# A change to a kernel

A Trainium2 kernel in raw Bass. Each change is traced through the code before it is run; then its result is given, and at the end why.

## The inputs

From the reference program:

~~~python
D_MODEL = 1024
BATCH = 1
SEQ = 512
DEPTH = 1
ROPE_THETA = 500000.0
EPS = 1e-6
Q_BLOCK = 128
NEG = -1e30
MLA_HEADS = 8
MLA_NOPE = 64
MLA_ROPE = 32
MLA_QK = MLA_NOPE + MLA_ROPE
MLA_V = 64
MLA_Q_LORA = 768
MLA_KV_LORA = 256
NSA_HEADS = 8
NSA_KV_GROUPS = 2
NSA_REP = NSA_HEADS // NSA_KV_GROUPS
NSA_HEAD = 64
NSA_ROT = NSA_HEAD // 4
CMP_LEN = 32
CMP_STRIDE = 16
CMP_HIDDEN = 256
SEL_LEN = 64
SEL_TOP = 8
SEL_Q_BLOCK = 64
WINDOW = 256
N_NSA_BRANCH = 3
FORCE_BONUS = 1e4
KV_W = NSA_KV_GROUPS * NSA_HEAD
N_BRANCH = 2
D_FF = -(-8 * D_MODEL // (3 * 256)) * 256
N_MOD = 6
IN_SIZES = (MLA_Q_LORA, MLA_KV_LORA, MLA_ROPE, NSA_HEADS * NSA_HEAD,
            KV_W, KV_W, KV_W, KV_W, KV_W, KV_W,
            NSA_HEADS * N_NSA_BRANCH, D_MODEL, D_MODEL)
D_IN = sum(IN_SIZES)
DEPTH_2 = 2
HEAD_DIM = 64
N_HEADS = D_MODEL // HEAD_DIM
N_HEADS_A = N_HEADS // 4
N_HEADS_B = N_HEADS // 4
N_HEADS_C = N_HEADS - N_HEADS_A - N_HEADS_B
WIDTH_A = N_HEADS_A * HEAD_DIM
def setup_inputs(seed=0):
    out = dict(first_inputs(seed))
    for name, value in second_inputs(seed + 1).items():
        if name != "x":
            out[name + "_2"] = value
    return out
def setup_inputs(seed=0):
    import zlib
    import numpy as np
    out = dict(_drawn_inputs(seed))
    spreads = {}
    factors = {'norm1_gain': 8.0,
     'mla_q_a_gain': 8.0,
     'mla_kv_a_gain': 8.0,
     'mla_q_gain': 8.0,
     'mla_k_gain': 8.0,
     'nsa_q_gain': 8.0,
     'nsa_kc_gain': 8.0,
     'nsa_ks_gain': 8.0,
     'nsa_kw_gain': 8.0,
     'cmp_pos_k': 8.0,
     'cmp_w1_k': 3.048,
     'cmp_w2_k': 3.172,
     'cmp_pos_v': 4.097,
     'norm2_gain': 7.092,
     'g_mix_2': 2.992,
     'lambda_k1_2': 4.108,
     'lambda_q2_2': 2.84,
     'g_diff_2': 42.848,
     'g_ffn_2': 7.945,
     'conv_b_2': 15.498,
     'g_final_2': 22.924}
    for name, (base, spread) in spreads.items():
        noise = np.random.default_rng([zlib.crc32(name.encode()), seed]).standard_normal(out[name].shape)
        drawn = base * np.exp(spread * noise) if base else spread * noise
        out[name] = __import__('jax').numpy.asarray(drawn.astype(out[name].dtype))
    for name, factor in factors.items():
        out[name] = (out[name] * factor).astype(out[name].dtype)
    return out
~~~

## The kernel

This version passes the check below. Parts that the changes do not touch are left out, as marked.

~~~python
import math
from contextlib import ExitStack
import numpy as np
import concourse.bass as bass
from concourse import mybir
D_MODEL, SEQ = 1024, 512
P = 128
KD = D_MODEL // P
TT = SEQ // P
LAYERS = 2
MLA_HEADS, MLA_NOPE, MLA_ROPE, MLA_V = 8, 64, 32, 64
MLA_QK = MLA_NOPE + MLA_ROPE
# ... lines 13 to 21 left out
D_FF = 2816
FB = D_FF // P
SLAB, PIECE = 2048, 512
# ... lines 25 to 33 left out
N_UP, N_DOWN, N_IN2 = D_FF // 128, FB // 2, 12
# ... lines 35 to 55 left out
        self.slot = [j % RING for j in range(total - 4)] + [4, 5, 6, 7]
        self.before, held = [], {}
        for j, slot in enumerate(self.slot):
            self.before.append(held.get(slot))
            held[slot] = j
        self.after = {before: j for j, before in enumerate(self.before) if before is not None}
# ... lines 62 to 72 left out
PAIRS, PLAIN, IN_HALVED = 8, 6, 4
# ... lines 74 to 87 left out
        self.first = (PLAIN + PAIRS) * layer
        self.split_parts = FB * (1 + layer)
        self.whole_hi = self.up + PLAIN - HALVED - 1 - layer - 10 * (1 + layer)
        self.parts = KD * 4 + 4 + (KD + 4) * layer
        self.slot = self.up % 2
# ... lines 93 to 105 left out
COUNTS = [PairCounts(layer) for layer in range(LAYERS)]
IN_ORDER = ("M1", "M2", "M4", "M5", "M6", "M3", "M7")
FORM = {"M4": 3, "M5": 2, "M6": 0, "M7": 1}
class InputCounts:
    def __init__(self, layer):
        self.layer = layer
        self.base = COUNTS[layer].up - N_IN2 - N_WOUT
        self.slot = self.base % 2
# ... lines 114 to 156 left out
def build(nc, xT_d, slabs_d, ada_d, c_d, cols_d, rows_d, consts_d, strips_d, pos_d, cpos_d,
# ... lines 158 to 162 left out
    with ctx:
# ... lines 164 to 167 left out
        xT = sb("xT", [P, KD, SEQ])
        raw = sb("raw", [P, 2, SLAB])
        w_hi = sb("w_hi", [P, 2, SLAB], f32r)
        w_lo = sb("w_lo", [P, 2, SLAB], f32r)
# ... lines 172 to 181 left out
        small = sb("small", [P, 64])
# ... lines 183 to 256 left out
        t3 = at("t3", 49152, [P, KD + 1, SEQ])
# ... lines 258 to 266 left out
        b_hi = at("b_hi", 77824, [P, FB, SEQ], f32r)
        b_lo = at("b_lo", 32768, [P, FB, SEQ], f32r)
# ... lines 269 to 277 left out
        t4 = at("t4", 81920, [P, KD + 1, SEQ])
# ... lines 279 to 287 left out
        ys_hi = [at(f"ys_hi{i}", 81920 + 8192 * i, [P, 4, 256], f32r) for i in range(4)]
        ys_lo = [at(f"ys_lo{i}", 86016 + 8192 * i, [P, 4, 256], f32r) for i in range(4)]
# ... lines 290 to 299 left out
        PS = ctx.enter_context(nc.psum_tensor("PS", [P, 8, 512], f32))
# ... lines 301 to 312 left out
        def col(name, i=0, n=1):
            a = COLS[name][0]
            return cols[:, a + i:a + i + n]
# ... lines 316 to 318 left out
        ident, mean_w = const("ident"), const("mean")
# ... lines 320 to 322 left out
        eps_c = small[:, 0:1]
# ... lines 324 to 333 left out
        hi_done, slab_split, slab_used = sem("hi_done"), sem("slab_split"), sem("slab_used")
# ... lines 335 to 338 left out
        x_ready, sq_ready, mean_ready, root_ready = sem("x_ready"), sem("sq_ready"), sem("mean_ready"), sem("root_ready")
        pair_ready, squares_folded = sem("pair_ready"), sem("squares_folded")
        part_ready, part_hi, part_low = sem("part_ready"), sem("part_hi"), sem("part_low")
        banks_drained, bank_done, bank_free = sem("banks_drained"), sem("bank_done"), sem("bank_free")
# ... lines 343 to 384 left out
        gates_silu, pair_done, b_hi_ready, b_low_ready = (sem("gates_silu"), sem("pair_done"), sem("b_hi_ready"),
                                                          sem("b_low_ready"))
        in_formed, xt_sum, xt_pool, xt_hi = sem("in_formed"), sem("xt_sum"), sem("xt_pool"), sem("xt_hi")
# ... lines 388 to 449 left out
        def _(sp):
# ... lines 451 to 484 left out
            def some_ada(o, part, home, first=None, ks=range(KD)):
                for k in ks:
                    if o + k >= 2:
                        sp.wait_ge(ada_used, o + k - 1)
                    if first and k < 2:
                        sp.wait_ge(*first)
# ... lines 491 to 518 left out
            first = KD * (4 + LAYERS) + 4 + 4 * LAYERS
            for k in range(0, KD, 2):
                sp.wait_ge(part_ready, first + k + 2)
                sp.dma_start(out_d[:, k:k + 2, :], t3[:, k:k + 2, :]).then_inc(stored, 16)
            sp.wait_ge(stored, 16 * KD // 2)
        @block.gpsimd
        def _(pool):
# ... lines 526 to 531 left out
            def split(slot, n, nth, first=False, piece=SLAB, size=SLAB):
                pool.wait_ge(slab_loaded[slot], 16 * nth + 16)
                if not first:
                    pool.wait_ge(slab_used, n - 1)
# ... lines 536 to 551 left out
            def layer_low(layer, ct):
                b11, b12, b21, b22 = (t3[:, k:k + 4, q:q + 256] for k in (0, 4) for q in (0, 256))
                x1, x2, x3, x4 = x_sums
# ... lines 555 to 561 left out
                pool.wait_ge(part_ready, ct.parts + KD)
                nc.gpsimd.tensor_tensor(x1[:], b12, b11, ALU.subtract).then_inc(part_ready, 1)
                pool.drain()
                nc.gpsimd.tensor_tensor(x2[:], b22, x1[:], ALU.subtract).then_inc(part_ready, 1)
                whole_low(ct.up + 4)
                nc.gpsimd.tensor_tensor(x3[:], b22, b12, ALU.subtract).then_inc(part_ready, 1)
                pool.drain()
                nc.gpsimd.tensor_tensor(x4[:], b21, x2[:], ALU.subtract).then_inc(part_ready, 1)
                whole_low(ct.up + 5)
                for n in range(PAIRS):
# ... lines 572 to 575 left out
                    nc.gpsimd.tensor_tensor(w_lo[:, v, 0:1024], raw[:, v, 0:1024], w_hi[:, v, 0:1024].bitcast(f32),
                                            ALU.subtract)
                    low(n, "M7").then_inc(op_pool_low, 1)
# ... lines 579 to 585 left out
                for a, b in ((0, 512), (512, 1024), (1024, 1536), (1536, 2048)):
                    pool.wait_ge(op_hi, ct.highs + 7 * PAIRS + (1 if b < 2048 else 2))
                    last = nc.gpsimd.tensor_tensor(w_lo[:, g, a:b], raw[:, g, a:b], w_hi[:, g, a:b].bitcast(f32),
# ... lines 589 to 593 left out
            def input_low(ct):
                def low(n, what):
                    pool.wait_ge(op_hi, ct.high(n, what))
                    return nc.gpsimd.tensor_tensor(in_ring(w_lo, ct, n, what), in_operand(ct, what),
                                                   in_ring(w_hi, ct, n, what).bitcast(f32), ALU.subtract)
                x3 = in_sums[FORM["M7"]]
                pool.wait_ge(in_formed, KD * (ct.layer + 1))
                nc.gpsimd.tensor_tensor(x3[:], in_form[:, 4:8, 256:512], in_form[:, 0:4, 256:512], ALU.subtract
                                        ).then_inc(xt_pool, 1)
                def release(n):
                    pool.wait_ge(w_summed, ct.sums + 4 * n + 4)
                    pool.drain().then_inc(slab_split, 1)
                for n in range(IN_HALVED):
                    low(n, "M1").then_inc(op_pool_low, 1)
# ... lines 608 to 621 stand in the diff
                    for half in (0, 1):
                        c = slice(1024 * half, 1024 * half + 1024)
                        pool.wait_ge(op_hi, ct.highs + 7 * IN_HALVED + 2 * s + half + 1)
                        last = nc.gpsimd.tensor_tensor(w_lo[:, slot, c], raw[:, slot, c], w_hi[:, slot, c].bitcast(f32),
# ... lines 626 to 629 left out
            def halved_low():
                for j, (what, n) in enumerate(PRODUCTS.order):
                    name = OPERAND[what]
                    if name in ("S1", "S4"):
                        continue
# ... lines 635 to 637 left out
                    nc.gpsimd.tensor_tensor(ring_slot(w_lo, j), operand(j), ring_slot(w_hi, j).bitcast(f32), ALU.subtract
                                            ).then_inc(slab_split if name == "A22" else op_pool_low, 1)
                own.skipped += HALVED + 1
            def split_first(n):
                pool.wait_ge(slab_loaded[n], 16)
                cuts = [slice(a, a + PIECE) for a in range(0, SLAB, PIECE)]
                def low(j):
                    pool.wait_ge(piece_hi, 4 * n + j + 1)
                    nc.gpsimd.tensor_tensor(w_lo[:, n, cuts[j]], raw[:, n, cuts[j]], w_hi[:, n, cuts[j]].bitcast(f32),
                                            ALU.subtract).then_inc(piece_split, 1)
                for j in range(4):
                    nc.gpsimd.tensor_tensor(w_hi[:, n, cuts[j]], raw[:, n, cuts[j]], zero[:, 0:PIECE], ALU.add
# ... lines 650 to 722 left out
            for n in [mlp0] + [mlp0 + N_UP + N_DOWN + layer * PER_LAYER + first for layer in range(LAYERS)
                               for first in (0, N_IN2 + N_WOUT)]:
# ... lines 725 to 728 left out
                for layer, ct in enumerate(COUNTS):
# ... lines 730 to 733 left out
                if n == mlp0:
# ... lines 735 to 739 left out
                    for u in (0, 1):
                        cut = slice(512 * u, 512 * u + 512)
                        if u:
                            pool.wait_ge(op_dve_low, PRODUCTS.dve_low[-1] + 1)
                        low = nc.gpsimd.tensor_tensor(w_lo[:, 0, cut], raw[:, 0, cut], w_hi[:, 0, cut].bitcast(f32),
                                                      ALU.subtract)
# ... lines 746 to 751 stand in the diff
                self.tile = self.value = self.map = self.pair = self.acopies = self.dcopies = 0
                self.turn = self.turn_a = self.turn_d = self.part = self.ffn = self.conv = 0
                self.x = self.free = self.pairs = self.roots = self.mixes = self.folds = 0
        def meeting(name, eng, at_):
# ... lines 756 to 762 left out
        def slab_view(t, slot, k, n):
            return t[:, slot, 0:k * n].rearrange("p (k n) -> p k n", k=k)
# ... lines 765 to 880 left out
        def whole(n, src, w, dst, scale):
# ... lines 882 to 923 left out
        def _(pe):
# ... lines 925 to 930 left out
            def norm(t, residual=True, warm=16):
                ks = (3, 5, 6, 7) if residual else range(KD)
                for k in ks:
                    if residual and k < 6:
                        pe.wait_ge(pair_ready, at_.pairs + 1)
                        at_.pairs += 1
                    else:
                        pe.wait_ge(sq_ready, KD * at_.norms + k + 1)
                    last = nc.tensor.matmul(PS[:, 0, :], mean_w, t[:, k, :], start=not residual and k == 0,
                                            stop=k == ks[-1])
                last.then_inc(mean_ready, 1)
                at_.norms += 1
                for _ in range(warm):
                    nc.tensor.matmul(PS[:, 7 if residual else 3, 0:256], ident, causal[:, 0:256], start=True, stop=True)
            def mean_of_first(t):
                def after(b):
                    if b == KD - 2:
                        pe.wait_ge(pair_ready, at_.pairs + 1)
                        at_.pairs += 1
                        nc.tensor.matmul(PS[:, 0, :], mean_w, t[:, 1, :], start=True, stop=False)
                return after
# ... lines 952 to 955 left out
            def slab_tokens(slot, hi, lo, k0, nk, n, banks, halves, start, stop, ready=None,
                            banks_ready=None, between=None):
                wh, wl = slab_view(w_hi, slot, nk, n), slab_view(w_lo, slot, nk, n)
# ... lines 959 to 986 left out
            def input_halves(ct, t, inside):
# ... lines 988 to 997 left out
                def mean(k):
                    if k == 3:
                        squares_mean(t, 4)
                def product(n, what):
# ... lines 1002 to 1026 left out
                    bank, first = in_bank(n, what), what in ("M1", "M2", "M4", "M5")
                    wh, wl = in_ring(w_hi, ct, n, what), in_ring(w_lo, ct, n, what)
                    for i in (0, 1):
                        out = PS[:, bank, 256 * i:256 * i + 256]
                        for k in range(4):
                            ts = slice(128 * i, 128 * i + 128)
                            if what in FORM:
                                xh, xl = ys_hi[FORM[what]][:, k, ts], ys_lo[FORM[what]][:, k, ts]
                            else:
                                k0, q0 = {"M1": (0, 0), "M2": (4, 0), "M3": (4, 256)}[what]
                                ts = slice(q0 + 128 * i, q0 + 128 * i + 128)
                                xh, xl = f_hi[:, k0 + k, ts], f_lo[:, k0 + k, ts]
                            nc.tensor.matmul(out, xh, wh[:, k, :], start=first and i == k == 0, stop=False,
                                             skip_group_check=True)
# ... lines 1041 to 1057 left out
            def slab_features(slot, nk, n, hi_k, lo_k, bank_of, start, stop, ready=None, bank_ready=None,
                              order=None, banks_signal=False, after=None, first_signal=None):
                wh, wl = slab_view(w_hi, slot, nk, n), slab_view(w_lo, slot, nk, n)
                steps = ([(k, b) for b in order for k in range(nk)] if order
                         else [(k, b) for k in range(nk) for b in range(n // 128)])
                for k, b in steps:
# ... lines 1064 to 1067 left out
                    bs = slice(128 * b, 128 * b + 128)
# ... lines 1069 to 1077 left out
            def project(hi, lo, n, ready, bank_ready=None, after=None, by_bank=1, first=0):
                for s in range(first, n):
                    pe.wait_ge(slab_split, at_.slab + 1)
                    slab_features(at_.slab % 2, 2, 1024, lambda k: hi[:, 2 * s + k, :], lambda k: lo[:, 2 * s + k, :],
# ... lines 1082 to 1084 left out
                                  after=after if s == n - 1 else None)
                    at_.slab += 1
            def project_halves(t):
                base, par = at_.slab, at_.slab % 2
# ... lines 1089 to 1095 left out
                for s in range(N_DOWN):
# ... lines 1097 to 1099 left out
                    slab_features((par + s) % 2, 2, 1024, lambda k: b_hi[:, 2 * s + k, :], lambda k: b_lo[:, 2 * s + k, :],
# ... lines 1101 to 1104 left out
                                  banks_signal=s == N_DOWN - 1)
# ... lines 1106 to 1112 left out
            def up_halves():
# ... lines 1114 to 1119 left out
                for j, (what, n) in enumerate(PRODUCTS.order):
# ... lines 1121 to 1127 left out
                    if n == 0 and what in ("M5", "M6", "M7", "M4"):
                        pe.wait_ge(part_low, at_.part + {"M5": 1, "M6": 3, "M7": 2, "M4": 4}[what])
# ... lines 1130 to 1144 left out
                    if what in ("M6", "M3", "M7"):
                        pe.wait_ge(snapped, 3 * n + {"M6": 1, "M3": 2, "M7": 3}[what])
                    out = PS[:, 4 + n % 2 if what == "M2" else 2 + n % 2 if what in ("M5", "M3") else n % 2, 0:256]
                    wh, wl = ring_slot(w_hi, j), ring_slot(w_lo, j)
                    for k in range(4):
                        xh, xl = moving_half(what, k)
                        first = what in ("M1", "M5", "M2") and k == 0
# ... lines 1152 to 1154 left out
                    last.then_inc(slab_used if what == "M4" else op_used, 1)
# ... lines 1156 to 1162 left out
            def gates():
                ready, par = part_waits(), at_.slab % 2
# ... lines 1165 to 1173 left out
            def early_pair(base, layer):
                def bank_free_of(b):
                    pe.wait_ge(x_ready, at_.x + b + 1)
# ... lines 1177 to 1181 left out
            def up_pairs(layer):
                ct = COUNTS[layer]
                base, par = at_.slab, at_.slab % 2
# ... lines 1185 to 1193 left out
                def product(n, what):
# ... lines 1195 to 1201 left out
                    if n == 0 and what in ("M5", "M6", "M7", "M4"):
                        pe.wait_ge(part_low, x_at + {"M5": 1, "M6": 2, "M7": 3, "M4": 4}[what])
# ... lines 1204 to 1212 left out
                    if what in ("M6", "M3", "M7"):
                        pe.wait_ge(snapped, ct.snaps + 3 * n + {"M6": 1, "M3": 2, "M7": 3}[what])
                    out = PS[:, 5 if what == "M2" else 6 if what in ("M5", "M3") else 4, 0:256]
                    wh, wl = pair_ring(w_hi, ct, n, what), pair_ring(w_lo, ct, n, what)
                    for k in range(4):
                        xh, xl = moving_half(what, k)
                        first = what in ("M1", "M5", "M2") and k == 0
                        nc.tensor.matmul(out, wh[:, k, :], xh, start=first, stop=False, skip_group_check=True)
                        nc.tensor.matmul(out, wh[:, k, :], xl, start=False, stop=False, skip_group_check=True)
                        last = nc.tensor.matmul(out, wl[:, k, :], xh, start=False, stop=k == 3, skip_group_check=True)
                    last.then_inc(slab_used if what == "M4" else op_used, 1)
                def value(n, b):
                    wh, wl = slab_view(w_hi, 1 - ct.slot, 8, 256), slab_view(w_lo, 1 - ct.slot, 8, 256)
                    bs = slice(128 * b, 128 * b + 128)
# ... lines 1227 to 1231 left out
                    for k in range(KD):
                        last = three(PS[:, b, :], wh[:, k, bs], wl[:, k, bs], f_hi[:, k, :], f_lo[:, k, :],
                                     k == 0, k == KD - 1)
                    last.then_inc(slab_used if b else up_first, 1)
                for n in range(PAIRS):
                    for what in SEVEN[:6]:
                        product(n, what)
                    value(n, 0)
                    product(n, "M4")
# ... lines 1241 to 1246 stand in the diff
                def bank_ready(b):
                    if b < 2:
                        pe.wait_ge(conv_ready, ct.feats + FB - 1 + b)
                    elif b == 2:
# ... lines 1251 to 1256 left out
                        pe.wait_ge(c11_taken, ct.taken + PAIRS)
                    else:
                        pe.wait_ge(c12_taken, ct.taken + PAIRS)
                for n in range(N_DOWN):
# ... lines 1261 to 1273 stand in the diff
                for n, it in enumerate(items):
                    src, w = it[0], (P if split else it[1])
                    if ready:
                        ready(n)
# ... lines 1278 to 1498 left out
            wh, wl = slab_view(w_hi, at_.slab % 2, 2, 1024), slab_view(w_lo, at_.slab % 2, 2, 1024)
            for tt in range(TT):
# ... lines 1501 to 1512 left out
                last.then_inc(kv_done if tt < TT - 1 else slab_used, 1)
# ... lines 1514 to 1549 left out
            project(m_hi, m_lo, N_WOUT, part_waits(),
                    lambda b: pe.wait_ge(bank_free, at_.free + 8 + b + 1), mean_of_first(t3), by_bank=2)
# ... lines 1552 to 1562 left out
            for layer in range(LAYERS):
# ... lines 1564 to 1627 left out
                pe.wait_ge(slab_split, at_.slab + 1)
                slab_features(at_.slab % 2, 2, 1024, lambda k: o_hi[:, k, :], lambda k: o_lo[:, k, :],
                              lambda b: b, True, False, ready=lambda k: pe.wait_ge(turned_dve, base + order.index(k) + 1),
                              bank_ready=o2_banks, order=(0, 1, 2, 4, 5, 6, 7, 3), after=last_turn)
                at_.slab += 1
# ... lines 1633 to 1639 stand in the diff
            at_ = Place()
            meet = meeting("act", act, at_)
            A = nc.scalar.activation
            def norm(t, hi, shift=None, residual=True):
                A(small[:, 8:9], eps_c, ACT.Sqrt)
                for k in range(KD):
                    if residual:
                        act.wait_ge(x_ready, at_.x + k + 1)
                    A(PS[:, k, :] if residual and k in (0, 2, 4) else t[:, k, :], xT[:, k, :], ACT.Square
                      ).then_inc(sq_ready, 1)
                if residual:
                    at_.x += KD
                at_.norms += 1
                act.wait_ge(mean_ready, at_.norms)
                at_.roots += 1
                A(t[:, KD, :] if residual else PS[:, 1, :], PS[:, 0, :], ACT.Sqrt, bias=eps_c).then_inc(root_ready, 1)
                if hi is not None:
                    high_parts(t, hi, shift)
            def high_parts(t, hi, shift=None):
                for k in range(KD):
                    act.wait_ge(part_ready, at_.part + k + 1)
                    if shift is None:
                        A(hi[:, k, :], t[:, k, :], ACT.Copy).then_inc(part_hi, 1)
                    else:
                        A(hi[:, k, :], t[:, k, :], ACT.Identity, bias=shift[:, k:k + 1]).then_inc(part_hi, 1)
                at_.part += KD
            def gained(t, hi, gain):
                A(small[:, 8:9], eps_c, ACT.Sqrt)
                for k in range(KD):
                    act.wait_ge(x_ready, at_.x + k + 1)
                    A(PS[:, 5, :] if k == 5 else t[:, k, :], xT[:, k, :], ACT.Square).then_inc(sq_ready, 1)
                    A(hi[:, k, :], xT[:, k, :], ACT.Copy, scale=gain[:, k:k + 1]).then_inc(gain_hi, 1)
                for k in range(KD):
                    A(in_form[:, k, :], xT[:, k, :], ACT.Copy, scale=gain[:, k:k + 1]).then_inc(in_formed, 1)
                at_.x += KD
                at_.norms += 1
                at_.mixes += 1
            def input_halves(ct):
                layer = ct.layer
                def form_high(what, ready, n):
                    act.wait_ge(ready, n)
                    A(ys_hi[FORM[what]][:], in_sums[FORM[what]][:], ACT.Copy).then_inc(xt_hi, 1)
                def high(n, what):
# ... lines 1683 to 1688 left out
                    A(in_ring(w_hi, ct, n, what), in_operand(ct, what), ACT.Copy).then_inc(op_hi, 1)
                def last_high(s, half):
                    m, c = ct.base + N_IN2 - 2 + s, slice(1024 * half, 1024 * half + 1024)
                    act.wait_ge(slab_loaded[m % 2], 16 * (m // 2) + 16)
                    A(w_hi[:, m % 2, c], raw[:, m % 2, c], ACT.Copy).then_inc(op_hi, 1)
# ... lines 1694 to 1698 left out
                act.wait_ge(slab_used, ct.base + 1)
# ... lines 1700 to 1704 left out
                A(tok, tok, ACT.Sqrt, bias=eps_c).then_inc(root_ready, 1)
# ... lines 1706 to 1708 left out
                act.wait_ge(slab_used, ct.base + 2)
# ... lines 1710 to 1714 left out
                for n in range(IN_HALVED):
                    final = n == IN_HALVED - 1
# ... lines 1717 to 1721 left out
                    act.wait_ge(slab_used, ct.slab(n, 0) + 1)
# ... lines 1723 to 1741 left out
                    act.wait_ge(slab_used, ct.slab(n, 1) + 1)
# ... lines 1743 to 1761 left out
            def attend(jobs, ring, also=None, late=None):
# ... lines 1763 to 1765 left out
                for step in range(plan.steps):
                    if step < n:
# ... lines 1768 to 1772 left out
                        A(probs_slot(ring, plan.slots[step], 128 * nb),
                          masked_slot(ring, plan.masks[step], 128 * nb), ACT.Exp,
                          scale=-1.0,
                          bias=negmax[:, step % 8:step % 8 + 1],
# ... lines 1777 to 1800 left out
            def first_mod(k):
                act.wait_ge(mod_summed, k + 1)
                A(mod[:, KD + k:KD + k + 1], mod[:, KD + k:KD + k + 1], ACT.Identity, scale=col("norm1", k),
                  bias=norm1_b[:, k:k + 1])
# ... lines 1805 to 2067 left out
            def mlp(layer):
# ... lines 2069 to 2096 left out
                def high(n, what):
                    j = SEVEN.index(what)
                    if n == 0 and j < 4:
                        act.wait_ge(slab_used, ct.up + PLAIN - 1)
                    elif what == "M2":
                        act.wait_ge(slab_used, ct.gate_slab(n - 1) + 1)
# ... lines 2103 to 2109 left out
                    A(pair_ring(w_hi, ct, n, what), pair_operand(ct, n, what), ACT.Copy).then_inc(op_hi, 1)
# ... lines 2111 to 2113 left out
                def b_high(f):
                    act.wait_ge(prod_ready, ct.feats + f + 1)
                    A(b_hi[:, f, :], a_all[:, f, :], ACT.Copy).then_inc(b_hi_ready, 1)
                def sum_high(i):
                    act.wait_ge(part_ready, at_.part + i + 1)
# ... lines 2119 to 2139 left out
                for n in range(PAIRS):
                    to = g_all[:, n % 2]
                    final = n == PAIRS - 1
                    act.wait_ge(slab_loaded[v], 16 * (ct.value_slab(n) // 2) + 16)
                    act.wait_ge(slab_used, ct.value_slab(n) - 1)
                    for a in (0, 1024):
                        A(w_hi[:, v, a:a + 1024], raw[:, v, a:a + 1024], ACT.Copy).then_inc(hi_done, 1)
# ... lines 2147 to 2159 left out
                    if final:
                        act.wait_ge(slab_loaded[g], 16 * ((ct.up + N_UP) // 2) + 16)
                        act.wait_ge(op_used, ct.used(n, "M7"))
                        A(w_hi[:, g, 0:1536], raw[:, g, 0:1536], ACT.Copy).then_inc(op_hi, 1)
# ... lines 2164 to 2169 left out
                    act.wait_ge(slab_used, ct.gate_slab(n) + 1)
                    A(to[:, 1, 0:256], PS[:, 4, 0:256], ACT.Copy).then_inc(c21_taken, 1)
                    if final:
                        A(w_hi[:, g, 1536:2048], raw[:, g, 1536:2048], ACT.Copy).then_inc(op_hi, 1)
# ... lines 2174 to 2179 left out
                for f in range(2, FB):
                    if f >= 4 and f % 2 == 0:
                        act.wait_ge(slab_used, ct.up + N_UP + f // 2 - 1)
# ... lines 2183 to 2186 left out
            for layer in range(LAYERS):
                gained(t4, f_hi, col("mix", layer * KD, KD))
                input_halves(INPUTS[layer])
                act.wait_ge(lam_summed, layer + 1)
                A(small[:, 4:6], small[:, 4:6], ACT.Exp).then_inc(lam_ready, 1)
# ... lines 2192 to 2202 left out
                act.wait_ge(slab_used, at_.slab)
# ... lines 2204 to 2211 left out
                def o2_also(step):
                    if step == DIFF_SQ:
                        act.wait_ge(out_used, m0 + 8)
                        A(sq_2[:], O2[:, :, 768:1024], ACT.Square).then_inc(diff_sq, 1)
                    if step == DIFF_ROOT:
                        act.wait_ge(diff_sum, layer + 1)
                        A(stats[:, 0:16], stats[:, 0:16], ACT.Sqrt, scale=1.0 / HD, bias=eps_c).then_inc(diff_root, 1)
# ... lines 2219 to 2222 left out
                        n = o2_step[step - 1]
                        o2_high(n, O2_TURNS[n][1])
                attend(two_jobs, (ring_2, ring_x, ring_y), also=o2_also, late=single_turns)
                o2_high(KD - 1, 3)
# ... lines 2227 to 2233 stand in the diff
            at_ = Place()
            meet = meeting("dve", dve, at_)
            V = nc.vector
            def then(_ins):
                dve.drain()
# ... lines 2239 to 2247 left out
            def norm(t, hi, lo, scale, shift=None, kept=None):
                at_.norms += 1
                at_.roots += 1
                dve.wait_ge(root_ready, at_.roots)
                inv = t[:, KD, :] if kept is None else kept[:]
                then(V.reciprocal(inv, t[:, KD, :]))
                scaled(t, hi, lo, inv, scale, shift)
            def scaled(t, hi, lo, inv, scale, shift=None):
                for k in range(KD + 1):
                    if k < KD:
                        V.scalar_tensor_tensor(out=t[:, k, :], in0=xT[:, k, :], scalar=scale[:, k:k + 1],
                                               in1=inv, op0=ALU.mult, op1=ALU.mult
                                               ).then_inc(part_ready, 1)
# ... lines 2261 to 2263 left out
            def banks(use):
                for b in range(8):
                    if b < 7:
                        dve.wait_ge(bank_done, at_.bank + b + 1)
                    else:
                        dve.wait_ge(slab_used, at_.slab)
                    use(b)
                at_.bank += 7
            def residual(n, t, factor=None, gained=None, early=None, layer=None):
# ... lines 2273 to 2285 left out
                def fold(k, n, into=PS[:, 5, :]):
                    dve.wait_ge(sq_ready, KD * at_.norms + n)
# ... lines 2288 to 2291 left out
                def use(k):
# ... lines 2293 to 2297 left out
                    i_.then_inc(x_ready, 1)
# ... lines 2299 to 2302 left out
                    if k in (2, 4, 6) and not folded:
                        pair = k - 2
                        dve.wait_ge(sq_ready, KD * at_.norms + pair + 2)
# ... lines 2306 to 2318 left out
                if folded:
# ... lines 2320 to 2322 left out
                    fold(7, 8, t[:, 7, :]).then_inc(squares_folded, 1)
                if gained is not None:
# ... lines 2325 to 2333 left out
                    dve.wait_ge(mean_ready, at_.norms + 1)
# ... lines 2335 to 2339 left out
                    dve.wait_ge(xt_hi, 4 * at_.mixes + 1)
# ... lines 2341 to 2344 left out
                    dve.wait_ge(root_ready, at_.roots)
                    V.reciprocal(tok, tok)
                    dve.drain().then_inc(tok_inv, 1)
                    dve.wait_ge(xt_hi, 4 * at_.mixes - 2)
# ... lines 2349 to 2721 left out
            def mlp_halves():
# ... lines 2723 to 2725 left out
                x1, x2, x3, x4 = x_sums
# ... lines 2727 to 2783 left out
                def b_low(f):
                    dve.wait_ge(b_hi_ready, f + 1)
                    V.tensor_tensor(b_lo[:, f, :], a_all[:, f, :], b_hi[:, f, :].bitcast(f32), ALU.subtract
                                    ).then_inc(b_low_ready, 1)
# ... lines 2788 to 2823 left out
            def mlp(layer):
# ... lines 2825 to 2841 left out
                def sums(n):
# ... lines 2843 to 2852 left out
                    if n > 0:
                        dve.wait_ge(op_pool_low, ct.low(n - 1, "M7"))
                    V.tensor_tensor(s3, a11, a21, ALU.subtract).then_inc(w_summed, 1)
                def low(n, what):
                    dve.wait_ge(op_hi, ct.high(n, what))
                    V.tensor_tensor(pair_ring(w_lo, ct, n, what), pair_operand(ct, n, what),
                                    pair_ring(w_hi, ct, n, what).bitcast(f32), ALU.subtract).then_inc(op_dve_low, 1)
                def take(n, what, bank, half, q, signal):
# ... lines 2861 to 2864 left out
                    V.tensor_tensor(to, PS[:, bank, 0:256], to, ALU.add).then_inc(signal, 1)
                def b_low(f):
                    dve.wait_ge(b_hi_ready, ct.split_parts + f + 1)
                    V.tensor_tensor(b_lo[:, f, :], a_all[:, f, :], b_hi[:, f, :].bitcast(f32), ALU.subtract
                                    ).then_inc(b_low_ready, 1)
                for b in (0, 1):
                    if b == 0:
                        dve.wait_ge(up_first, ct.first + 2)
                    else:
                        dve.wait_ge(slab_used, at_.slab + 2)
# ... lines 2875 to 2893 left out
                for n in range(PAIRS):
# ... lines 2895 to 2897 left out
                    V.tensor_tensor(w_lo[:, v, 1024:2048], raw[:, v, 1024:2048], w_hi[:, v, 1024:2048].bitcast(f32),
# ... lines 2899 to 2904 left out
                    take(n, "M7", 4, 1, 256, c22_taken)
# ... lines 2906 to 2913 left out
                    product(PLAIN + 2 * n)
                taps(FB - 1)
                product(FB - 1)
                for f in range(2, FB):
# ... lines 2918 to 2925 stand in the diff
                drained = N_IN // 2 + 1 + N_GATE + 5 * layer
                ct = INPUTS[layer]
                chunk_parts = (((0, 8, DIFF), (256, 8, DIFF)), ((256, 4, HD),), ((0, 4, HD),), ((0, 8, HD),), ((0, 8, HD),))
                def rope(chunk):
# ... lines 2930 to 2936 left out
                    if chunk == 3:
                        for i, (a, b) in enumerate((("lq1", "lk1"), ("lq2", "lk2"))):
                            then(V.tensor_tensor_reduce(out=lam_junk[:], in0=row(a, layer * DIFF, DIFF),
                                                        in1=row(b, layer * DIFF, DIFF), scale=1.0, scalar=0.0,
                                                        op0=ALU.mult, op1=ALU.add, accum_out=small[:, 4 + i:5 + i]))
# ... lines 2942 to 2949 left out
                def last_sums(n):
# ... lines 2951 to 2954 left out
                    if n > 0:
                        dve.wait_ge(op_pool_low, ct.low(n - 1, "M7"))
                    V.tensor_tensor(in_s3, blocks["A11"], blocks["A21"], ALU.subtract).then_inc(w_summed, 1)
                def low(n, what):
                    dve.wait_ge(op_hi, ct.high(n, what))
                    V.tensor_tensor(in_ring(w_lo, ct, n, what), in_operand(ct, what),
                                    in_ring(w_hi, ct, n, what).bitcast(f32), ALU.subtract).then_inc(op_dve_low, 1)
# ... lines 2962 to 2968 left out
                dve.wait_ge(slab_used, ct.base + 2)
# ... lines 2970 to 2972 left out
                dve.wait_ge(xt_hi, 4 * layer + 3)
# ... lines 2974 to 2977 left out
                for n in range(IN_HALVED):
# ... lines 2979 to 2994 left out
                    dve.wait_ge(slab_used, ct.slab(n, 1) + 1)
                    take(n, "M7", 1, 1).then_inc(c22_taken, 1)
                    take(n, "M7", 1, 0).then_inc(c21_taken, 1)
# ... lines 2998 to 3013 left out
                then(V.tensor_tensor(lam_c, small[:, 5:6], small[:, 4:5], ALU.subtract))
# ... lines 3015 to 3017 left out
                dve.wait_ge(slab_used, at_.slab)
# ... lines 3019 to 3025 left out
                def o2_also(step):
# ... lines 3027 to 3030 left out
                    if step == DIFF_SCALE:
                        dve.wait_ge(diff_root, layer + 1)
                        then(V.reciprocal(stats[:, 0:16], stats[:, 0:16]))
# ... lines 3034 to 3042 left out
                        o2_low(n, O2_TURNS[n][1])
                attend(two_jobs, (ring_2, ring_x, ring_y), s_banks=3, also=o2_also, late=single_turns)
                o2_low(KD - 1, 3)
                at_.turn += KD
# ... lines 3047 to 3053 stand in the diff
    import concourse.bacc as bacc
    from concourse import mybir
    from concourse.bass_utils import run_bass_kernel_spmd
    arrays = host_arrays({k: np.asarray(v) for k, v in inputs.items()})
# ... lines 3058 to 3065 left out
def host_arrays(a):
# ... lines 3067 to 3077 left out
    cq, ckv, kpe, qn, kc, vc, ks, vs, kw, vw, gn, gm1, gm2 = (w[:, edges[i]:edges[i + 1]] for i in range(13))
    qn = qn.reshape(D_MODEL, GROUPS, REP, HD).transpose(0, 2, 1, 3).reshape(D_MODEL, -1)
    first = np.concatenate([qn, kc, vc, ks, vs, cq, ckv], 1)
# ... lines 3081 to 3086 left out
    stream = slabs(first, 4, 512) + slabs(tail, 4, TAIL) + slabs(a["mla_w_q_b"][0], 2, MLA_HEADS * MLA_QK)
# ... lines 3088 to 3090 left out
    for layer in range(LAYERS):
# ... lines 3092 to 3136 left out
~~~

## The check

Each version is built for the chip and then run in the instruction-level simulator with its race detector on. The run must end, and the outputs must be finite and agree with the reference within bounds. A version can fail by a data race, a semaphore race, a deadlock, NaN or inf, wrong values, a read of memory that it has not written, or a refusal by the build. The simulator fills memory that was never written with NaN and refuses most reads of bytes that still belong to an earlier tile.

## Change 1, to the kernel above

~~~diff
--- before.py
+++ after.py
@@ -608,14 +608,14 @@
                     if n > 0:
                         release(n)
                     low(n, "M2").then_inc(op_pool_low, 1)
+                    if n == 0:
+                        pool.wait_ge(xt_hi, 4 * ct.layer + 4)
+                        nc.gpsimd.tensor_tensor(ys_lo[FORM["M7"]][:], x3[:], ys_hi[FORM["M7"]][:].bitcast(f32),
+                                                ALU.subtract)
                     low(n, "M4").then_inc(op_pool_low, 1)
                     if n == 0:
                         release(n)
                     release(n)
-                    if n == 0:
-                        pool.wait_ge(xt_hi, 4 * ct.layer + 4)
-                        nc.gpsimd.tensor_tensor(ys_lo[FORM["M7"]][:], x3[:], ys_hi[FORM["M7"]][:].bitcast(f32),
-                                                ALU.subtract)
                     low(n, "M7").then_inc(op_pool_low, 1)
                 for s in (0, 1):
                     slot = (ct.slot + s) % 2
@@ -746,6 +746,13 @@
                     low.then_inc(slab_split, 1)
                     at += 1
             run(at, N_SLABS)
+            squares0, folds0 = KD * (2 + 2 * LAYERS), 2 * LAYERS
+            for half, n in ((0, KD), (1, KD - 2)):
+                q = slice(256 * half, 256 * half + 256)
+                for k in range(1, n):
+                    pool.wait_ge(sq_ready, squares0 + KD * half + k + 1)
+                    nc.gpsimd.tensor_tensor(t3[:, 0, q], t3[:, 0, q], t3[:, k, q], ALU.add).then_inc(squares_folded, 1)
+                    pool.drain()
         class Place:
             def __init__(self):
                 self.meets = self.slab = self.drain = self.norms = self.bank = 0
@@ -1241,6 +1248,37 @@
                     value(n, 1)
                 at_.part += 4
                 at_.slab += N_UP
+            def closing_halves(slot, s, t):
+                wh, wl = slab_view(w_hi, slot, 2, 1024), slab_view(w_lo, slot, 2, 1024)
+                x0 = KD * (2 * LAYERS + 1)
+                def half_mean(half, ks, bank):
+                    for k in ks:
+                        if k == 0:
+                            pe.wait_ge(squares_folded, at_.folds + (KD - 1 if half == 0 else 2 * KD - 4))
+                        else:
+                            pe.wait_ge(sq_ready, KD * at_.norms + KD * half + k + 1)
+                        last = nc.tensor.matmul(PS[:, bank, 0:256], mean_w, t[:, k, 256 * half:256 * half + 256],
+                                                start=k == ks[0], stop=k == ks[-1], skip_group_check=True)
+                    last.then_inc(mean_ready, 1)
+                for half in (0, 1):
+                    q = slice(256 * half, 256 * half + 256)
+                    for b in range(KD):
+                        bs = slice(128 * b, 128 * b + 128)
+                        if half == 1:
+                            pe.wait_ge(x_ready, x0 + b + 1)
+                        for k in (0, 1):
+                            if half == b == 0:
+                                pe.wait_ge(b_low_ready, COUNTS[LAYERS - 1].split_parts + 2 * s + k + 1)
+                            xh, xl = b_hi[:, 2 * s + k, q], b_lo[:, 2 * s + k, q]
+                            nc.tensor.matmul(PS[:, b, q], wh[:, k, bs], xh, start=False, stop=False, skip_group_check=True)
+                            nc.tensor.matmul(PS[:, b, q], wh[:, k, bs], xl, start=False, stop=False, skip_group_check=True)
+                            last = nc.tensor.matmul(PS[:, b, q], wl[:, k, bs], xh, start=False, stop=k == 1,
+                                                    skip_group_check=True)
+                        last.then_inc(slab_used if half == 1 and b == KD - 1 else bank_done, 1)
+                        if half == 1 and b == 3:
+                            pe.wait_ge(x_ready, x0 + KD + 1)
+                            half_mean(0, (0,), 0)
+                half_mean(1, (0, 6, 7), 1)
             def project_pairs(t, mean, layer):
                 ct = COUNTS[layer]
                 base, par = at_.slab, at_.slab % 2
@@ -1261,13 +1299,15 @@
                     pe.wait_ge(slab_split, base + n + 1)
                     if n == 0:
                         pe.wait_ge(b_low_ready, ct.split_parts + 2)
+                    if mean and n == N_DOWN - 1:
+                        closing_halves((par + n) % 2, n, t)
+                        continue
                     slab_features((par + n) % 2, 2, 1024, lambda k: b_hi[:, 2 * n + k, :], lambda k: b_lo[:, 2 * n + k, :],
-                                  lambda b: b, n == 0, n == N_DOWN - 1,
+                                  lambda b: b, n == 0, n == (N_DOWN - 2 if mean else N_DOWN - 1),
                                   ready=(lambda k: pe.wait_ge(b_low_ready, ct.split_parts + 2 * n + k + 1)) if n else None,
                                   bank_ready=bank_ready if n == 0 else None,
                                   order=(3, 7, 5, 6, 4, 0, 1, 2) if n == 0 else range(KD) if n == N_DOWN - 1 else None,
-                                  banks_signal=n == N_DOWN - 1,
-                                  after=mean_of_first(t) if n == N_DOWN - 1 and mean else None)
+                                  banks_signal=n == N_DOWN - 1)
                 at_.slab += N_DOWN
             def turn(items, split=False, bank0=0, ready=None):
                 counts = None if split else turned_counts(items)
@@ -1633,7 +1673,6 @@
                 project(o_hi, o_lo, N_WOUT, lambda k: pe.wait_ge(turned_dve, base + order.index(k) + 1),
                         None, first=1)
                 mlp(t4 if layer < LAYERS - 1 else t3, layer == LAYERS - 1, layer)
-            norm(t3, warm=0)
             meet()
         @block.scalar
         def _(act):
@@ -2227,7 +2266,18 @@
                 at_.turn += KD
                 at_.slab += N_WOUT
                 mlp(layer)
-            norm(t3, None)
+            A(small[:, 8:9], eps_c, ACT.Sqrt)
+            def half_root(half):
+                act.wait_ge(mean_ready, at_.norms + half + 1)
+                A(PS[:, 2 + half, 0:256], PS[:, half, 0:256], ACT.Sqrt, bias=eps_c).then_inc(root_ready, 1)
+            for half in (0, 1):
+                q = slice(256 * half, 256 * half + 256)
+                for k in range(KD):
+                    act.wait_ge(x_ready, at_.x + KD * half + k + 1)
+                    A(t3[:, k, q], xT[:, k, q], ACT.Square).then_inc(sq_ready, 1)
+                    if half == 1 and k == 3:
+                        half_root(0)
+            half_root(1)
             meet()
         @block.vector
         def _(dve):
@@ -2918,8 +2968,10 @@
                     b_low(f)
                 at_.slab += N_UP
                 following = layer + 1
-                residual(N_DOWN, t4 if following < LAYERS else t3, None,
-                         col("mix", following * KD, KD) if following < LAYERS else None)
+                if following < LAYERS:
+                    residual(N_DOWN, t4, None, col("mix", following * KD, KD))
+                else:
+                    at_.slab += N_DOWN
             mlp_halves()
             for layer in range(LAYERS):
                 at_.slab += N_IN2
@@ -3047,7 +3099,29 @@
                 at_.turn_a += KD
                 residual(N_WOUT, t3, early=col("ffn", layer * KD, KD), layer=layer)
                 mlp(layer)
-            norm(t3, None, None, col("final", 0, KD))
+            def half_inverse(half):
+                q = slice(256 * half, 256 * half + 256)
+                dve.wait_ge(root_ready, at_.roots + half + 1)
+                then(V.reciprocal(PS[:, 2, q], PS[:, 2 + half, 0:256]))
+            for half in (0, 1):
+                q = slice(256 * half, 256 * half + 256)
+                for b in range(KD):
+                    if half == 1 and b == KD - 1:
+                        dve.wait_ge(slab_used, at_.slab)
+                    else:
+                        dve.wait_ge(bank_done, at_.bank + KD * half + b + 1)
+                    V.tensor_tensor(xT[:, b, q], xT[:, b, q], PS[:, b, q], ALU.add).then_inc(x_ready, 1)
+                    if half == 1 and b == 4:
+                        half_inverse(0)
+            def scale_part(k, q):
+                return V.scalar_tensor_tensor(out=t3[:, k, q], in0=xT[:, k, q], scalar=col("final", 0, KD)[:, k:k + 1],
+                                              in1=PS[:, 2, q], op0=ALU.mult, op1=ALU.mult)
+            whole, first, second = slice(0, 512), slice(0, 256), slice(256, 512)
+            for k in range(4):
+                scale_part(k, first)
+            half_inverse(1)
+            for k in range(KD):
+                scale_part(k, second if k < 4 else whole).then_inc(part_ready, 1)
             meet()
 def kernel(**inputs):
     import numpy as np
~~~

### Trace

1. The hunks, in order.
- H1, pool `input_low`: the `ys_lo[FORM["M7"]]` subtract and its `xt_hi` wait move ahead of `low(n, "M4")` and the releases.
- H2, pool tail: 12 in-place adds into `t3[:, 0, q]`; waits on `sq_ready`, increments `squares_folded`.
- H3, PE `closing_halves`: the last down slab by token halves into `PS[:, b, q]`; means into banks 0 and 1; `x_ready`, `bank_done`, `slab_used`, `b_low_ready`, `mean_ready`.
- H4, PE `project_pairs`: calls it at `n` = 10 when `mean`; `stop` moves to `n` = 9; `mean_of_first` is dropped.
- H5, PE: the final `norm(t3, warm=0)` goes.
- H6, ACT: squares by half into `t3`; roots into `PS[:, 2 + half, 0:256]`.
- H7, DVE: the last `residual` becomes `at_.slab += N_DOWN`.
- H8, DVE tail: adds into `xT`, reciprocals into `PS[:, 2, q]`, scaled output into `t3`, eight `part_ready` increments.

2. H1. Can the earlier `xt_hi` wait block ACT? ACT's `form_high` waits on a `ready` given in left-out lines; if ACT needed `op_pool_low` of M4 or `slab_split` before its fourth `xt_hi`, a cycle would form, and those lines are left out. The subtract still carries no increment; `low(n, "M4").then_inc` and two `pool.drain()` now follow it. Pool's `xt_hi` wait covers ACT's M7 copy of `in_sums`. Nothing printed fails here.

3. Counters. `x0` = 8·5 = 40. From the printed ACT code, `at_.x` gains 8 per residual norm and per `gained`: norm2, gained 0, ffn 0, gained 1, ffn 1 make 40, with the first norm called `residual=False` by its default pattern; 40 agrees. `squares0` = 8·6 = 48: six norms (first, norm2, two gained, two ffn), as `KD * at_.norms` in PE. `folds0` = 4; the PE's `at_.folds` is formed in left-out lines. Pool increments 7 then 5, so folds+7 and folds+12 = `2 * KD - 4` match PE's waits.

4. `bank_done`. PE increments 8 in half 0, 7 in half 1, then `slab_used`. DVE waits `at_.bank + b + 1` (1..8), then +9..+15, then `slab_used >= at_.slab` with `N_DOWN` added in H7. The removed `banks` did not run, so `at_.bank` is the prior base. The counts meet.

5. Half 0 and half 1 in PSUM. DVE reads `PS[:, b, 0:256]` after `bank_done`; PE's next write to bank b, half 1, waits `x_ready >= 40 + b + 1`, which that read increments. So the bank is never shared. All matmuls have `start=False`; the bits were set for all 512 columns by slab 0, and nothing clears them before. The `stop` at `n` = 9 does no harm on the chip: the Trainium skill, PSUM — Partial Sum Buffer, says the last flag has no effect on hardware and that hardware allows a synchronised read in mid-group.

6. Means. `half_mean(0, (0,), 0)` follows `x_ready >= 49`, DVE's read of bank 0 half 1; its `start=True` clears only bank 0, already drained. `half_mean(1, (0, 6, 7), 1)` waits `squares_folded >= folds+12`: pool's k = 5 add waited `sq_ready >= 62`, ACT's square k = 5 waited `x_ready >= 54`, beyond DVE's read of bank 1 at 50. Sums: half 0 folds k = 1..7 into k = 0; half 1 folds 1..5 and adds 6 and 7 in PSUM. All eight squares are counted.

7. Roots. `half_root(0)` comes after the wait `x_ready >= 52`; DVE's bank 2 read incremented 51. It writes `PS[:, 2, 0:256]`. `half_root(1)` writes bank 3, read by DVE at 52. Both are closed by those waits.

8. Bank 2 later. `half_inverse(0)` waits `root_ready + 1` and works in place; ACT does not return to bank 2. `half_inverse(1)` reads bank 3 after `root_ready + 2` and writes `PS[:, 2, 256:512]`, columns the earlier `scale_part(k, first)` does not read. `then` drains before each use. `scale_part` takes one PSUM tensor input, fp32 writes: legal.

9. Deadlock? DVE at half 1, b = 4 waits root 0; ACT issues it after `x_ready` 52 and `mean_ready + 1`; PE issues mean 0 after b = 3, needing `x_ready` 49 and folds+7; pool needs `sq_ready` 56, from `x_ready` 48. DVE's b = 4 needs `bank_done` +13, which PE gives after mean 0, and mean 0 needs nothing past `x_ready` 49. Root 1 needs squares to 64, from `x_ready` 56, which follows `half_inverse(0)`. The chain has no cycle.

10. `t3` overwrites. `scale_part(k, first)`, k = 0..3, writes `t3[:, k, 0:256]`, read by pool (folds) and PE (mean 0); both precede `mean_ready + 1`, hence `root_ready + 1`. The second-half and whole writes follow `root_ready + 2`, after mean 1 and folds+12. The store waits `part_ready >= 60 + k + 2`; eight increments remain, and the four unsignalled ops lie before the drain in `half_inverse(1)`. DVE's read of `xT[:, 7, ...]` after its own write: first-half ops read k ≤ 3 columns 0:256 written before the drain in `half_inverse(0)`; later ones follow the second drain.

11. Who else owns `t3`'s bytes? `t3` lies at 49152 and spans 9·2048 = 18432 bytes, to 67584. `b_lo` lies at 32768, 22 rows of 2048, to 77824. So `t3[:, k]` is `b_lo` row 8+k, k = 0..8 being rows 8..16. `closing_halves` reads rows 20 and 21 (bytes 73728 to 77824), outside `t3`. ACT's first square follows `bank_done` of slab 10, and the Trainium skill, TensorE: Matmul & The Clock Gate, says matmuls finish in program order, so rows 8..16 are read by then. `b_hi` begins at 77824. Pool and PE read only `t3` bytes ACT has just written under that name.

12. `squares_folded` gets a second source. Earlier increments come from DVE `fold(7, 8, ...)`, four by `folds0`, all before PE's waits of the last ffn norm; pool's first increment follows `sq_ready >= 50`, long after. `folds0` is unused in pool. If the removed final `residual` were folded it would not be in PE's `at_.folds` at this point. Pool's half-0 increments are drained one by one, so folds+7 is met in one way only.

13. Removed waits. The dropped PE `norm` waited on `pair_ready`, whose increments leave with the DVE `residual` and `mean_of_first`: three pairs out, 1 + 2 waits out. `slab_split` is still waited before the `continue`. Pool's in-place adds are separated by `pool.drain()`, and the first waits `sq_ready` k+1 ≥ 2, covering k = 0. Whether the omitted part of `residual` applied a factor: it was called with `None`.

14. Weighing. No printed line shows a race, a cycle or a lost term. The open points are the left-out ACT order in step 2 and the simulator's view of matmuls after `stop`, which `skip_group_check=True` addresses. The riskiest new access is ACT's write to `PS[:, 2, 0:256]`, closed by `act.wait_ge(x_ready, at_.x + KD * half + k + 1)` at k = 3. The forecast is a pass.

Verdict before the run: it passes the check (chance of passing: 66 in 100).

### Result

The version passed the check. It also gave the right result on a Trainium2 chip.

## Why change 1 passed

A near version failed with a data race:

~~~text
PsumBankConflict: PSUM bank conflict (core 0): PE WRITE(PS) and the earlier DVE READ(PS) both use PSUM bank 0, partitions 0-31, and nothing orders them: the earlier instruction is DVE instruction #2157 and engine PE is only synchronized with DVE instructions through #2156.
Prior Instruction I-23265 : DVE TensorTensor wait:S[bank_done]>=50 out=[dt.float32@xT_set:[[4096, 128], [1, 256]]] in=[dt.float32@xT_set:[[4096, 128], [1, 256]], dt.float32@PS_set:[[4096, 128], [1, 256]]] op=AluOpType.add  update:S[x_ready]++1
[cut]
~~~

From that version to this one:

~~~diff
--- before.py
+++ after.py
@@ -1265,4 +1265,6 @@
                     for b in range(KD):
                         bs = slice(128 * b, 128 * b + 128)
+                        if half == 1:
+                            pe.wait_ge(x_ready, x0 + b + 1)
                         for k in (0, 1):
                             if half == b == 0:
@@ -2267,7 +2269,6 @@
             A(small[:, 8:9], eps_c, ACT.Sqrt)
             def half_root(half):
-                q = slice(256 * half, 256 * half + 256)
                 act.wait_ge(mean_ready, at_.norms + half + 1)
-                A(PS[:, 2, q], PS[:, half, 0:256], ACT.Sqrt, bias=eps_c).then_inc(root_ready, 1)
+                A(PS[:, 2 + half, 0:256], PS[:, half, 0:256], ACT.Sqrt, bias=eps_c).then_inc(root_ready, 1)
             for half in (0, 1):
                 q = slice(256 * half, 256 * half + 256)
@@ -3102,5 +3103,5 @@
                 q = slice(256 * half, 256 * half + 256)
                 dve.wait_ge(root_ready, at_.roots + half + 1)
-                then(V.reciprocal(PS[:, 2, q], PS[:, 2, q]))
+                then(V.reciprocal(PS[:, 2, q], PS[:, 2 + half, 0:256]))
             for half in (0, 1):
                 q = slice(256 * half, 256 * half + 256)
~~~

The change holds because every shared use of a PSUM bank in the new tail is ordered by bank, not by columns. The weakest place is `closing_halves`: PE writes `PS[:, b, q]` for tokens 256:512 after DVE was released to read tokens 0:256 of the same bank in `V.tensor_tensor(xT[:, b, q], xT[:, b, q], PS[:, b, q], ALU.add).then_inc(x_ready, 1)`. The line that keeps it right is `if half == 1: pe.wait_ge(x_ready, x0 + b + 1)`, met only by that add's completion (40 + b + 1).

The near version lacks this wait. Its message names the prior instruction: I-23265, the 256-column DVE add reading bank 0, waiting `bank_done>=50` and updating `x_ready`. The PE instruction is cut, but the first line reports a PE write to bank 0. After that add is released PE writes bank 0 only in the `half == 1`, `b == 0` matmuls, which there wait on nothing from DVE's tail, and in `half_mean(0, (0,), 0)`, which waits `x_ready >= 49` in both versions. The other two hunks of the diff move the second root from bank 2 to bank 3, away from DVE's `scale_part(k, first)` reads of bank 2; the message does not report that place.

The rule is in the message, which names only the bank and partitions, and in the Trainium skill, PSUM — Partial Sum Buffer: two engines on one bank and quadrant collide even at disjoint columns, with status 1004 and wrong reads. No chip run of the near version is shown; that page predicts harm whenever the accesses overlap. Matmuls finish in program order, so DVE's later half-1 reads after `bank_done` meet no slab matmul in their bank; the mean writes into banks 0 and 1 are held behind those reads by `x_ready >= 49` and by the `squares_folded` chain (step 6).

The trace in hindsight. Step 5 decided it: it tied PE's half-1 write to `x_ready >= 40 + b + 1` and judged by bank.

Step 9 says "DVE's b = 4 needs `bank_done` +13, which PE gives after mean 0, and mean 0 needs nothing past `x_ready` 49": this and the counts 48, 56, 62, 51, 52 recount correctly. 

Steps 2, 3 (`at_.folds`, the first norm's `residual=False`), 12 and 13 (`pair_ready`, `factor`) rested on left-out lines or a guess. The pass settles the ACT order doubted in step 2, the counter bases, and the matmuls after `stop`.

To carry over. When a matmul output is split into column halves of one PSUM bank so that another engine can drain the first half early, check that PE's writes to the second half wait on an increment that covers that engine's read, as here the one attached to it; disjoint columns do not separate them.
